# A change to a kernel

A Trainium2 kernel in raw Bass. Each change is traced through the code before it is run; then its result is given, and at the end why.

## The inputs

From the reference program:

~~~python
D_MODEL = 2048
BATCH = 1
SEQ = 512
DEPTH = 1
HEAD_DIM = 64
D_RWKV = 1024
D_FOX = D_MODEL - D_RWKV
H_RWKV = D_RWKV // HEAD_DIM
H_FOX = D_FOX // HEAD_DIM
D_DECAY_LORA = 64
D_AAA_LORA = 64
D_GATE_LORA = 160
D_FF = 4 * D_MODEL
D_PLE = 256
Q_BLOCK = 128
NORM_EPS = 1e-6
GN_EPS = 64e-5
N_SHIFT = 3 * D_RWKV + D_DECAY_LORA + D_AAA_LORA + D_GATE_LORA
D_IN = N_SHIFT + 3 * D_FOX + H_FOX
RWKV_SPLITS = [D_RWKV, 2 * D_RWKV, 3 * D_RWKV, 3 * D_RWKV + D_DECAY_LORA, 3 * D_RWKV + D_DECAY_LORA + D_AAA_LORA]
FOX_SPLITS = [D_FOX, 2 * D_FOX, 3 * D_FOX]
kernel_name = "hybrid_rwkv7_fox_parallel_heads"
_drawn_inputs = setup_inputs
def setup_inputs(seed: int = 0) -> dict:
    key = jax.random.key(seed)
    ks = jax.random.split(key, 32)
    f32 = jnp.float32
    def nrm(k, shape, scale):
        return jax.random.normal(k, shape, f32) * scale
    L = DEPTH
    return {
        "x": nrm(ks[0], (BATCH, SEQ, D_MODEL), 1.0),
        "p": nrm(ks[1], (DEPTH, BATCH, SEQ, D_PLE), 1.0),
        "norm_mix": 1.0 + nrm(ks[2], (L, D_MODEL), 0.02),
        "w_in": nrm(ks[3], (L, D_MODEL, D_IN), D_MODEL ** -0.5),
        "mu_shift": 0.5 + nrm(ks[4], (L, N_SHIFT), 0.1),
        "w0": nrm(ks[5], (L, D_RWKV), 0.5),
        "w2": nrm(ks[6], (L, D_DECAY_LORA, D_RWKV), D_DECAY_LORA ** -0.5),
        "a0": nrm(ks[7], (L, D_RWKV), 0.1),
        "a2": nrm(ks[8], (L, D_AAA_LORA, D_RWKV), D_AAA_LORA ** -0.5),
        "g2": nrm(ks[9], (L, D_GATE_LORA, D_RWKV), D_GATE_LORA ** -0.5),
        "k_k": 0.85 + nrm(ks[10], (L, D_RWKV), 0.02),
        "k_a": 1.0 + nrm(ks[11], (L, D_RWKV), 0.02),
        "r_k": nrm(ks[12], (L, H_RWKV, HEAD_DIM), 0.1),
        "gn_w": 1.0 + nrm(ks[13], (L, D_RWKV), 0.02),
        "gn_b": nrm(ks[14], (L, D_RWKV), 0.02),
        "b_f": 3.0 + nrm(ks[15], (L, H_FOX), 1.0),
        "q_norm": 1.0 + nrm(ks[16], (L, HEAD_DIM), 0.02),
        "k_norm": 1.0 + nrm(ks[17], (L, HEAD_DIM), 0.02),
        "w_out": nrm(ks[18], (L, D_MODEL, D_MODEL), D_MODEL ** -0.5),
        "norm_mlp": 1.0 + nrm(ks[19], (L, D_MODEL), 0.02),
        "w_ff1": nrm(ks[20], (L, D_MODEL, D_FF), D_MODEL ** -0.5),
        "w_ff2": nrm(ks[21], (L, D_FF, D_MODEL), D_FF ** -0.5),
        "norm_ple": 1.0 + nrm(ks[22], (L, D_MODEL), 0.02),
        "w_ple_gate": nrm(ks[23], (L, D_MODEL, D_MODEL), D_MODEL ** -0.5),
        "w_ple_proj": nrm(ks[24], (L, D_PLE, D_MODEL), D_PLE ** -0.5),
        "norm_final": 1.0 + nrm(ks[25], (D_MODEL,), 0.02),
    }
def setup_inputs(seed=0):
    import zlib
    import numpy as np
    out = dict(_drawn_inputs(seed))
    spreads = {}
    factors = {'norm_mix': 3.358,
     'a0': 2.994,
     'k_k': 200.0,
     'k_a': 5.58,
     'gn_w': 58.112,
     'gn_b': 62.768,
     'q_norm': 32.492,
     'k_norm': 37.654,
     'norm_mlp': 11.604,
     'norm_ple': 200.0,
     'norm_final': 20.369,
     'p': 8.0,
     'w_ple_gate': 8.0,
     'w_ple_proj': 8.0}
    for name, (base, spread) in spreads.items():
        noise = np.random.default_rng([zlib.crc32(name.encode()), seed]).standard_normal(out[name].shape)
        drawn = base * np.exp(spread * noise) if base else spread * noise
        out[name] = __import__('jax').numpy.asarray(drawn.astype(out[name].dtype))
    for name, factor in factors.items():
        out[name] = (out[name] * factor).astype(out[name].dtype)
    return out
~~~

## The kernel

This version passes the check below. Parts that the changes do not touch are left out, as marked.

~~~python
import numpy as np
from contextlib import ExitStack
import concourse.bass as bass
from concourse import mybir
F32 = mybir.dt.float32
F32R = mybir.dt.float32r
ALU = mybir.AluOpType
ACT = mybir.ActivationFunctionType
AX = mybir.AxisListType
P = 128
D = 2048
T = 512
KT = D // P
HD = 64
DR = 1024
NPAIR = DR // P
FF = 4 * D
FG = FF // D
DPLE = 256
C = 64
NC = T // C
N_SHIFT = 3 * DR + 64 + 64 + 160
EPS = 1e-6
GN_EPS = 64e-5
UK = KT // 2
NEG = -1e30
Z_TILES = 50
Z_PAIR = 6
Z_COLUMNS = (DR, 0, 2 * DR, N_SHIFT, N_SHIFT + DR, N_SHIFT + 2 * DR)
C_ID, C_ONE, C_MASK, C_LVL = 0, 128, 256, 384
C_BLK, C_HEAD, C_HEADT, C_CAUS = 768, 896, 898, 1026
C_EYE2, C_RESET = 1154, 1218
C_SPREAD = C_RESET + T
C_COLS = C_SPREAD + 4 * P
# ... lines 35 to 56 left out
def build(nc, x, p, norm_mix, w_in, mu_shift, w0, w2, a0, a2, g2, k_k, k_a, r_k, gn_w, gn_b, b_f, q_norm,
# ... lines 58 to 60 left out
    def sg(name):
        if name not in sems:
            sems[name] = ctx.enter_context(nc.semaphore(name))
        return sems[name]
    def sb(name, shape, where, dt=F32):
        n = 4
        for s in shape[1:]:
            n *= s
        t = nc.alloc_sbuf_tensor_at(name, shape, dt, offset=where[0])
        where[0] += (n + 63) // 64 * 64
        return t
# ... lines 72 to 91 left out
    def const(c, n, parts=slice(0, P)):
        return cst[parts, c:c + n]
    ident, ones, eye2 = const(C_ID, P), const(C_ONE, P), const(C_EYE2, C)
    head_of = const(C_HEAD, 2)
    acc = [nc.alloc_psum_tensor(f"acc{i}", [P, T], F32) for i in range(2)]
    bank = [nc.alloc_psum_tensor(f"bank{i}", [P, T], F32) for i in range(6)]
    def dram(name, shape):
        return nc.dram_tensor(name, shape, F32, kind="Internal").ap()
    z_d = dram("z_d", (Z_TILES, P, T))
    zo_d = dram("zo_d", (48, T))
    h_d = dram("h_d", (KT, P, T))
    ab_d = dram("ab_d", (NC, P, NPAIR, 4, C))
    v_d = dram("v_d", (NC, P, NPAIR, C))
    bonus_d = dram("bonus_d", (NPAIR, P, T))
    fox_d = dram("fox_d", (NPAIR, P, T))
# ... lines 107 to 114 left out
    N_PAR = len(rows) + 4 + 2
    def pc(name, i=0):
        return par[:, bass.ds(col[name] + i, 1)]
    def flat(a):
        if len(a.shape) == 3:
            a = a.rearrange("a h d -> a (h d)")
        return a.rearrange("(a n) -> a n", a=1) if len(a.shape) == 1 else a
    def w_view(w):
        return w.rearrange("a (k p) n -> p (a k) n", p=P)
# ... lines 124 to 150 left out
    t2 = sb("t2", [P, T], at)
    ab = sb("ab", [P, NC, 4, C], at)
    bon = sb("bon", [P, T], at)
    cq = sb("cq", [P, T // P, 16], at)
# ... lines 155 to 212 left out
    N_CLEAR = len(diagonals)
    H = NPAIR // 2
    gbank = [bank[0:4], acc + bank[4:6]]
    pairs = [slice(g * H, (g + 1) * H) for g in range(2)]
    def flat2(t):
        return t.rearrange("p a t -> p (a t)")
    def m3(b, n=NPAIR):
        return b.rearrange("p (n t) -> p n t", n=n)
    def half(g, k, parts=slice(0, P)):
        return m3(gbank[g][k][parts, 0:H * C], H)
# ... lines 223 to 225 left out
    sgb = sb("sgb", [32, T], keep)
    ec = sb("ec", [P, NPAIR, NC], keep)
    assert side_end <= h_end - 3 * 2048 - 256 - 2048, side_end - h_end
    assert keep[0] <= h_end and at[0] <= h_end - 3 * 2048 - 256 - 2048, (at[0], h_end)
# ... lines 230 to 235 left out
    NB = 4
# ... lines 237 to 254 left out
    Z_ODD = 2
    M_OUT = Z_TILES
    M_FF = M_OUT + KT
    M_GATE = M_FF + FG * 2 * KT
    M_END = M_GATE + KT
    logit_banks = [bank[2][:, 0:P], bank[2][:, P:3 * P], bank[3][:, 0:3 * P], bank[4][:, :]]
    prob_banks = [bank[0][:, :], bank[5][:, P:], bank[2][:, 0:2 * P], bank[5][:, 0:P]]
    with nc.Block() as block:
        @block.sync
        def _(sp):
            def unit(slot, src, n):
                sp.wait_ge(sg("w_split"), n + 1)
                sp.dma_start(w_raw[:, slot, :, :], src).then_inc(sg(f"w_landed{slot}"), 16)
            def stream(view, row, column, m, tiles, outer=0):
                with sp.Fori(0, tiles // 2) as i:
                    for b in range(2):
                        for s in range(2):
                            unit(s, view[:, row + s * UK:row + (s + 1) * UK, bass.ds(i * (2 * P) + (column + b * P), P)],
                                 i * 4 + outer + Z_ODD + 2 * m + 2 * b + s)
# ... lines 274 to 294 left out
            def pair_units(i, m, t):
                for s in range(2):
                    unit(s, w_in_v[:, s * UK:(s + 1) * UK, bass.ds(i * P + (Z_COLUMNS[t] + (m - 2) // Z_PAIR * P), P)],
                         i * (2 * Z_PAIR) + (Z_ODD + 2 * m + s))
            def load_pair(i):
# ... lines 300 to 304 left out
                for t, dst in enumerate((kin, rin, vin, qin, k_in)):
                    dst = dst[:, 1:] if t < 3 else dst[:, :]
                    sp.dma_start(dst, z_d[bass.ds(i * Z_PAIR + (2 + t), 1), :, :].rearrange("a p t -> (a p) t")).then_inc(sg("side_landed"), 16)
                sp.dma_start(wa_in[0:64, :], w2[0, :, bass.ds(i * P, P)]).then_inc(sg("side_landed"), 16)
# ... lines 309 to 312 left out
            def load_fox_v(i):
                sp.wait_ge(sg("ev_free1"), i * 48 + 80)
                sp.dma_start(v_in[:, :], z_d[bass.ds(i * Z_PAIR + 7, 1), :, :].rearrange("a p t -> (a p) t")).then_inc(sg("fv_landed"), 16)
# ... lines 316 to 340 left out
            def load_chunk(b, n, j=0):
                chunk = bass.ds(j * 2 + n, 1)
                a, be, ka, v, ar = loads[b]
                for hf in range(2):
                    ph = slice(hf * HD, (hf + 1) * HD)
                    for dst, kind in ((a, 0), (be, 2), (ka, 3)):
                        sp.dma_start(dst[ph, :, hf, :], ab_d[chunk, ph, :, kind, :].rearrange("a p n t -> (a p) n t")).then_inc(sg(f"chunk_landed{b}"), 16)
                    sp.dma_start(v[ph, :, hf, :], v_d[chunk, ph, :, :].rearrange("a p n t -> (a p) n t")).then_inc(sg(f"chunk_landed{b}"), 16)
                sp.dma_start(ar[:, :, :, :], ab_d[chunk, :, :, 0:2, :].rearrange("a p n k t -> (a p) n k t")).then_inc(sg(f"chunk_landed{b}"), 16)
# ... lines 350 to 352 left out
            for k in range(4):
                sp.dma_start(yb[:, 2 * k:2 * k + 2, :], bonus_d[2 * k:2 * k + 2, :, :].rearrange("n p t -> p n t")).then_inc(sg("output_landed"), 16)
            sp.dma_start(g2a[:, :], g2[0, 0:P, :]).then_inc(sg("output_landed"), 16)
            sp.dma_start(g2b[:, :], g2[0, P:P + 32, :]).then_inc(sg("output_landed"), 16)
            with sp.Fori(0, NC // 2 - 1) as j:
                for b in range(2):
                    sp.wait_ge(sg("y_multiplied"), j * 4 + (2 * b + 4))
                    load_chunk(b, b + 2, j)
            sp.wait_ge(sg("y_taken"), 2 * NC + 2)
            sp.wait_ge(sg("state_ready"), 2 * NC + 2)
            sp.wait_ge(sg("state_bd_ready_a"), 2 * NC + 2)
            sp.wait_ge(sg("state_bd_ready_b"), 2 * NC + 2)
            sp.dma_start(spread4[:, :, :], consts[0:8, C_SPREAD:C_SPREAD + 4 * P].rearrange("p (s n) -> p s n", s=4)).then_inc(sg("output_landed"), 16)
            for k in range(4):
                sp.dma_start(yf[:, 2 * k:2 * k + 2, :], fox_d[2 * k:2 * k + 2, :, :].rearrange("n p t -> p n t")).then_inc(sg("output_landed"), 16)
            for k in range(4):
                if k == 2:
# ... lines 370 to 374 left out
            with sp.Fori(0, FG) as g:
                for view, m0, row, cc in ((ff1_v, 0, 0, D), (ff2_v, KT, KT, 0)):
                    with sp.Fori(0, KT // 2) as i:
                        for b in range(2):
                            for s in range(2):
                                r0 = s * UK
                                src = (view[:, r0:r0 + UK, bass.ds(g * D + i * (2 * P) + b * P, P)] if cc else
                                       view[:, bass.ds(g * KT + r0, UK), bass.ds(i * (2 * P) + b * P, P)])
                                unit(s, src, g * (4 * KT) + i * 4 + (Z_ODD + 2 * (M_FF + m0) + 2 * b + s))
            def gate_units(n, i=0):
                for s in range(2):
                    unit(s, gate_v[:, s * UK:(s + 1) * UK, bass.ds(i * (2 * P) + n * P, P)], i * 4 + (Z_ODD + 2 * (M_GATE + n) + s))
# ... lines 387 to 389 left out
            def ple_weights(b, c0, n):
                sp.wait_ge(sg("ple_split"), n + 1)
                sp.dma_start(pw[:, b, :, :], ple_v[:, :, bass.ds(c0, P)]).then_inc(sg(f"ple_landed{b}"), 16)
# ... lines 393 to 407 left out
        def _(pe):
# ... lines 409 to 414 left out
            def gemm(dst, hi, lo, n, width=P, ready=None, beside=None):
                for s in range(2):
                    pe.wait_ge(sg("w_split"), n + s + 3)
                    for k in range(UK):
                        kt = s * UK + k
                        if ready is not None and k == 0:
                            pe.wait_ge(sg("operand_split"), ready + (UK if s == 0 else KT))
                        wh, wl = w_hi[:, s, k, 0:width], w_lo[:, s, k, 0:width]
                        mm(dst, wh, hi[:, kt, :], start=kt == 0, stop=False)
# ... lines 424 to 429 left out
            def tiles(m, count, hi, lo, ready=None, outer=0, after=None):
                with pe.Fori(0, count // 2) as i:
                    for b in range(2):
                        pe.wait_ge(sg("acc_taken"), i * 2 + outer + (m + b + 1))
                        gemm(acc[b][:, :], hi, lo, i * 4 + outer * 2 + (Z_ODD + 2 * m + 2 * b), ready=ready)
                        if after:
                            after(i, b)
            def spread_sumsq(n):
                pe.wait_ge(sg("squares_summed"), 2 + KT * (n + 1))
                mm(bank[3][:, :], ones, sumsq[:, :], start=True, stop=True).then_inc(sg("sumsq_spread"), 1)
# ... lines 440 to 456 left out
            def pair_tiles(i, m, beside):
                for t in range(Z_PAIR):
                    pe.wait_ge(sg("acc_taken"), i * Z_PAIR + (m + t + 1))
                    gemm(acc[t % 2][:, :], a_hi, a_lo, i * (2 * Z_PAIR) + (Z_ODD + 2 * (m + t)), beside=lambda u: beside(i, 2 * t + u))
            def once(i, at):
                if at == 8:
                    pe.wait_ge(sg("f_cumulated"), 1)
                    for q in range(T // P):
                        last = mm(bank[0][:, q * 16:(q + 1) * 16], f1[:, q * P:(q + 1) * P], ident[0:16, 0:16], start=True, stop=True)
                    last.then_inc(sg("c_transposed"), 1)
            def logits(i, k):
                ph = slice(k * HD, (k + 1) * HD)
                for q, dst in enumerate(logit_banks):
                    mm(dst, qh[ph, q * P:(q + 1) * P], kh[ph, 0:(q + 1) * P], start=True, stop=True).then_inc(sg("logits_done"), 1)
            def transpose_probs(i, k):
                pe.wait_ge(sg("probs_ready"), i * 2 + (k + 1))
                for j, dst in enumerate(prob_banks):
                    for q in range(j, T // P):
                        last = nc.tensor.transpose(dst[:, (q - j) * P:(q - j + 1) * P], pr[:, q, j * P:(j + 1) * P], ident)
                last.then_inc(sg("probs_t_done"), 1)
            def weigh_values(i, k):
                ph = slice(k * HD, (k + 1) * HD)
                pe.wait_ge(sg("probs_t_taken"), i * 2 + (k + 1))
                for j in range(T // P):
                    last = mm(bank[1][ph, j * P:], vtm[:, j, ph], prt[:, j, j * P:], start=j == 0, stop=j == T // P - 1)
                last.then_inc(sg("heads_done"), 1)
            def side(i, at):
                if at == 2:
                    pe.wait_ge(sg("side_landed"), i * 144 + 144)
                    pe.wait_ge(sg("fox_taken"), i + 1)
                    mm(bank[0][:, :], wa_in[0:64, :], tx[0:64, :], start=True, stop=True)
                    mm(bank[1][:, :], wa_in[64:128, :], tx[64:128, :], start=True, stop=True).then_inc(sg("lora_multiplied"), 1)
                    pe.wait_ge(sg("k_squares_ready"), i + 1)
                    pe.wait_ge(sg("qk_squares_ready"), i * 2 + 2)
                    for q in range(T // P):
                        for n, src in enumerate((t1[:, :], sq[:, 0, :], sq[:, 1, :])):
                            last = mm(bank[5][:, 6 * q + 2 * n:6 * q + 2 * n + 2], src[:, q * P:(q + 1) * P], head_of, start=True, stop=True)
                    last.then_inc(sg("head_sums_done"), 1)
                if at == 3.5:
                    pe.wait_ge(sg("head_inverse_ready"), i + 1)
                    for q in range(T // P):
                        last = mm(bank[5][0:6, q * P:(q + 1) * P], hr[:, 6 * q:6 * q + 6], ident, start=True, stop=True)
                    last.then_inc(sg("head_rows_done"), 1)
                if at == 4.5:
                    pe.wait_ge(sg("head_rows_ready"), i + 1)
                    for n in range(3):
                        last = mm(bank[2 + n][:, :], spread[:, n, :], hrt[0:6, :], start=True, stop=True)
                    last.then_inc(sg("head_spread"), 1)
                if at == 5:
                    pe.wait_ge(sg("fv_landed"), i * 16 + 16)
                    for q in range(T // P):
                        last = nc.tensor.transpose(bank[0][:, q * P:(q + 1) * P], v_in[:, q * P:(q + 1) * P], ident)
                    last.then_inc(sg("fv_done"), 1)
                if at == 6:
                    pe.wait_ge(sg("qk_ready"), i * 3 + 3)
                    logits(i, 0)
                if at == 8:
                    pe.wait_ge(sg("rk_ready"), i + 1)
                    mm(bank[1][:, :], const(C_BLK, P), t2[:, :], start=True, stop=True).then_inc(sg("bonus_summed"), 1)
                    pe.wait_ge(sg("fv_ready"), i + 1)
                    transpose_probs(i, 0)
                if at == 9:
                    pe.wait_ge(sg("bonus_taken"), i + 1)
                    weigh_values(i, 0)
                    logits(i, 1)
                if at == 11:
                    transpose_probs(i, 1)
                if at == 12:
                    weigh_values(i, 1)
            pair_tiles(0, 2, once)
            with pe.Fori(0, NPAIR - 1) as i:
                pair_tiles(i, 2 + Z_PAIR, side)
            for at in (2, 3.5, 4.5, 5, 6, 8, 9, 11, 12):
                side(NPAIR - 1, at)
            pe.wait_ge(sg("diagonals_cleared"), N_CLEAR)
            pe.wait_ge(sg("fox_taken"), NPAIR + 1)
            def each(g, dst, lhs, rhs, sem):
                for n in range(H):
                    last = mm(m3(dst, H)[:, n, :], lhs(g * H + n), rhs(g * H + n), start=True, stop=True)
                last.then_inc(sg(sem), 1)
            def chunk(j, b):
                abd, bbd, kbd, vbd, ars = loads[b]
                def wait(name, g, n, k):
                    pe.wait_ge(sg(name), j * (4 * n) + (2 * (b * n + k) - 1 + g))
                pe.wait_ge(sg(f"chunk_landed{b}"), 144 * j + 144)
                for k, src in enumerate((bbd, kbd)):
                    for g in range(2):
                        each(g, gbank[g][k][:, :], lambda n: flat2(src[:, n, :, :]), lambda n: flat2(ars[:, n, :, :]), "products_done")
                for k, src, free in ((2, bbd, "state_ready"), (3, kbd, "y_taken"), (0, vbd, "products_ready")):
                    for g in range(2):
                        if k:
                            wait(free, g, 1, 1)
                        else:
                            wait(free, g, 2, 1)
                        for n in range(H):
                            last = nc.tensor.transpose(gbank[g][k][:, n * P:(n + 1) * P], flat2(src[:, g * H + n, :, :]), ident)
                        last.then_inc(sg("transposes_done"), 1)
                for g in range(2):
                    wait("products_ready", g, 2, 2)
                    wait("x_bd_ready", g, 6, 1)
                    each(g, gbank[g][1][:, 0:H * C], lambda n: flat2(xbd[:, n, :, :]), lambda n: eye2, "xt0_done")
                for lv in range(1, 6):
                    for g in range(2):
                        wait("n_ready", g, 5, lv)
                        wait("xt_ready", g, 5, lv)
                        each(g, gbank[g][1][:, 0:H * C], lambda n: flat2(nbd[:, lv % 2, n, :, :]), lambda n: xt[:, n, :], "pt_done")
                    for g in range(2):
                        if lv == 1:
                            wait("transposes_taken", g, 3, 1)
                        wait("pt_ready_a", g, 5, lv)
                        wait("pt_ready_b", g, 5, lv)
                        each(g, gbank[g][2][:, 0:H * C], lambda n: flat2(ptbd[:, n, :, :]), lambda n: xs[:, n, :], "dx_done")
                    if lv < 5:
                        for g in range(2):
                            if lv == 1:
                                wait("transposes_taken", g, 3, 2)
                            wait("x_bd_ready", g, 6, lv)
                            each(g, gbank[g][3][:, 0:H * C], lambda n: flat2(xbd[:, n, :, :]), lambda n: pt[:, n, :], "dxt_done")
                for g in range(2):
                    wait("m_ready", g, 1, 1)
                    wait("v_stacked", g, 1, 1)
                    wait("state_ready", g, 1, 1)
                    for n in range(g * H, (g + 1) * H):
                        o = half(g, 0)[:, n % H, :]
                        mm(o, flat2(abd[:, n, :, :]), st[:, n, :], start=True, stop=False)
                        last = mm(o, flat2(mbd[:, n, :, :]), vst[:, n, :], start=False, stop=True)
                    last.then_inc(sg("r_done"), 1)
                for g in range(2):
                    wait("r_ready", g, 1, 1)
                    wait("x_bd_ready", g, 6, 6)
                    each(g, gbank[g][1][:, 0:H * C], lambda n: flat2(xbd[:, n, :, :]), lambda n: rr[:, n, :], "sa_done")
                for g in range(2):
                    wait("sa_ready_a", g, 1, 1)
                    wait("sa_ready_b", g, 1, 1)
                    for n in range(g * H, (g + 1) * H):
                        o = half(g, 2)[:, n % H, :]
                        mm(o, bt[:, n, :], sa[:, n, :], start=True, stop=False)
                        last = mm(o, ktm[:, n, :], vst[:, n, :], start=False, stop=True)
                    last.then_inc(sg("s_done"), 1)
                for g in range(2):
                    wait("state_bd_ready_a", g, 1, 1)
                    wait("state_bd_ready_b", g, 1, 1)
                    for n in range(g * H, (g + 1) * H):
                        o = half(g, 3)[:, n % H, :]
                        mm(o, flat2(stbd[:, n, :, :]), ars[:, n, 1, :], start=True, stop=False)
                        mm(o, flat2(sabd[:, n, :, :]), gb[:, n, 1, :], start=False, stop=False)
                        last = mm(o, vt[:, n, :], gk[:, n, 1, :], start=False, stop=True)
                    last.then_inc(sg("y_multiplied"), 1)
            with pe.Fori(0, NC // 2) as j:
                for b in range(2):
                    chunk(j, b)
            pe.wait_ge(sg("output_landed"), 16 * 11)
            pe.wait_ge(sg("y_taken"), 2 * NC + 2)
            for i in range(NPAIR // NB):
                for n in range(NB):
                    if i:
                        pe.wait_ge(sg("y_scaled"), NB * (i - 1) + n + 1)
                    mm(bank[n][:, :], const(C_BLK, P), y_all[:, NB * i + n, :], start=True, stop=True).then_inc(sg("mean_done"), 1)
                def gate(n):
                    if i:
                        pe.wait_ge(sg("y_finished"), NB * (i - 1) + n + 1)
                    f = slice((NB * i + n) * P, (NB * i + n + 1) * P)
                    mm(gate_banks[n][:, :], g2a[:, f], sga[:, :], start=True, stop=False)
                    mm(gate_banks[n][:, :], g2b[:, f], sgb[:, :], start=False, stop=True).then_inc(sg("gates_done"), 1)
                for n in range(NB - 1):
                    gate(n)
                if i:
                    pe.wait_ge(sg("y_finished"), NB * i)
                for n in range(NB):
                    pe.wait_ge(sg("y_squares_ready"), NB * i + n + 1)
                    for q in range(T // P):
                        last = mm(bank[5][:, 8 * q + 2 * n:8 * q + 2 * n + 2], squares[n][:, q * P:(q + 1) * P], head_of, start=True, stop=True)
                last.then_inc(sg("head_sums_done"), 1)
                pe.wait_ge(sg("head_inverse_ready"), NPAIR + i + 1)
                for q in range(T // P):
                    last = mm(bank[5][0:8, q * P:(q + 1) * P], hr[:, 8 * q:8 * q + 8], ident, start=True, stop=True)
                last.then_inc(sg("head_rows_done"), 1)
                pe.wait_ge(sg("head_rows_ready"), NPAIR + i + 1)
                for n in range(NB):
                    mm(bank[n][:, :], spread4[:, n, :], hrt[:, :], start=True, stop=True).then_inc(sg("head_spread"), 1)
                gate(NB - 1)
            pe.wait_ge(sg("operand_split"), 2 * KT)
            tiles(M_OUT, KT, a_hi, a_lo)
            spread_sumsq(1)
            with pe.Fori(0, FG) as g:
                tiles(M_FF, KT, b_hi, b_lo, ready=2 * KT, outer=g * (2 * KT))
                tiles(M_FF + KT, KT, a_hi, a_lo, ready=g * KT + 3 * KT, outer=g * (2 * KT))
            spread_sumsq(2)
            pe.wait_ge(sg("p_landed"), 16)
            for k in range(2):
                for q in range(T // P):
                    last = nc.tensor.transpose(bank[k][:, q * P:(q + 1) * P], p_in[:, q, k * P:(k + 1) * P], ident)
            last.then_inc(sg("p_transposed"), 1)
            pe.wait_ge(sg("p_split"), 1)
            def embed(i, b):
                pe.wait_ge(sg("ple_split"), 2 * i + b + 3)
                pe.wait_ge(sg("ple_taken"), 2 * i + b + 1)
                for k in range(2):
                    mm(bank[b][:, :], pw_hi[:, b, k, :], p_hi[:, k, :], start=k == 0, stop=False)
                    mm(bank[b][:, :], pw_hi[:, b, k, :], p_lo[:, k, :], start=False, stop=False)
                    last = mm(bank[b][:, :], pw_lo[:, b, k, :], p_hi[:, k, :], start=False, stop=k == 1)
                last.then_inc(sg("ple_done"), 1)
            tiles(M_GATE, KT, b_hi, b_lo, ready=(3 + FG) * KT, after=embed)
            spread_sumsq(3)
            with pe.Fori(0, KT // 2) as i:
                for b in range(2):
                    pe.wait_ge(sg("final_ready"), 2 * i + b + 1)
                    pe.wait_ge(sg("out_ready"), 2 * i + b + 1)
                    for q in range(T // P):
                        last = nc.tensor.transpose(bank[4 + b][:, q * P:(q + 1) * P], hn[:, b, q * P:(q + 1) * P], ident)
                    last.then_inc(sg("final_transposed"), 1)
        @block.scalar
        def _(act):
            act.sem_inc(sg("xt_taken"), 2)
            act.sem_inc(sg("y_taken"), 2)
            act.sem_inc(sg("state_bd_ready_a"), 2)
            act.sem_inc(sg("fox_taken"), 1)
            act.sem_inc(sg("fox_stored"), 16)
            act.sem_inc(sg("features_stored"), 48)
            act.sem_inc(sg("out_ready"), 2)
            A = nc.scalar.activation
            def settled():
                act.sem_inc(sg("act_waits_taken"), 1)
            def hi_unit(s, i, m, outer=0, a_turn=2):
                act.wait_ge(sg(f"w_landed{s}"), i * (16 * a_turn) + outer * 16 + 16 * (m + 3))
                act.wait_ge(sg("unit_done"), i * (2 * a_turn) + outer * 2 + (Z_ODD + 2 * m + s + 1))
                A(w_hi[:, s, :, :], w_raw[:, s, :, :], ACT.Copy).then_inc(sg("w_hi_ready"), 1)
            def next_units(i, m, outer=0):
                for s in range(2):
                    hi_unit(s, i, m + 1, outer)
            def fold(hi, gain, f, n, b, gains=True):
                act.wait_ge(sg("h_ready"), n + 1)
                if gains:
                    A(hi[:, bass.ds(f, 1), :], h[:, bass.ds(f, 1), :], ACT.Copy, scale=pc(gain, f)).then_inc(sg("operand_hi_ready"), 1)
                act.wait_ge(sg("squares_summed"), n + 1)
                settled()
                A(sq[:, b:b + 1, :], h[:, bass.ds(f, 1), :], ACT.Square).then_inc(sg("squares_ready"), 1)
            def root(n):
                act.wait_ge(sg("mean_square_ready"), n + 1)
                A(tmp[:, :], tmp[:, :], ACT.Sqrt).then_inc(sg("rms_ready"), 1)
            act.wait_ge(sg("parameters_transposed"), 1)
            A(par[:, :], bank[0][:, 0:160], ACT.Copy).then_inc(sg("parameters_ready"), 1)
            act.wait_ge(sg("parameters_ready"), 1)
            with act.Fori(0, KT // 2) as i:
                for b in range(2):
                    act.wait_ge(sg("x_transposed"), 2 * i + b + 3)
                    settled()
                    A(h[:, bass.ds(2 * i + b, 1), :], bank[1 + b][:, :].rearrange("p (a t) -> p a t", a=1), ACT.Copy).then_inc(sg("h_ready"), 1)
                    act.wait_ge(sg("h_ready"), 2 * i + b + 1)
                    act.sem_inc(sg("xt_taken"), 1)
                    fold(a_hi, "norm_mix", 2 * i + b, 2 * i + b, b)
            for s in range(2):
                act.wait_ge(sg(f"w_landed{s}"), 32)
                act.wait_ge(sg("unit_done"), s + 1)
                A(w_hi[:, s, :, 0:48], w_raw[:, s, :, 0:48], ACT.Copy).then_inc(sg("w_hi_ready"), 1)
            next_units(0, -1)
            root(0)
            def stage(m, count, outer=0, body=None, peel=False):
                with act.Fori(0, count // 2) as i:
                    for b in range(2):
                        next_units(i, m + b, outer)
                        if body:
                            body(i, b)
            stage(0, 2)
            def pair_tiles(i, m, beside):
                for t in range(Z_PAIR):
                    for s in range(2):
                        hi_unit(s, i, m + t + 1, a_turn=Z_PAIR)
                        beside(i, 2 * t + s + 1)
            def once(i, at):
                if at == 5:
                    act.wait_ge(sg("lora_shifted"), 1)
                    A(tx[0:64, :], t1[0:64, :], ACT.Tanh)
                    A(tx[64:128, :], t1[64:128, :], ACT.Copy)
                    act.wait_ge(sg("lora_shifted"), 2)
                    A(sga[:, :], t2[:, :], ACT.Sigmoid)
                    act.wait_ge(sg("lora_shifted"), 3)
                    A(sgb[:, :], ks[0:32, :], ACT.Sigmoid).then_inc(sg("lora_features_ready"), 1)
                if at == 6:
                    act.wait_ge(sg("f_prepared"), 1)
                    A(f2[:, :], f2[:, :], ACT.Exp, scale=-1.0).then_inc(sg("f_exp"), 1)
                    act.wait_ge(sg("f_exp"), 1)
                    A(f2[:, :], f2[:, :], ACT.Ln, bias=cst[0:16, C_ONE:C_ONE + 1]).then_inc(sg("f_log"), 1)
                if at == 8:
                    act.wait_ge(sg("c_ready"), 1)
                    act.dma_start(c_d, f3[:, :]).then_inc(sg("c_stored"), 16)
                    act.wait_ge(sg("c_transposed"), 1)
                    A(cq[:, :, :], bank[0][:, 0:64].rearrange("p (q n) -> p q n", q=4), ACT.Copy).then_inc(sg("cq_ready"), 1)
            def exps(i, k):
                for q in range(T // P):
                    act.wait_ge(sg("logits_max_ready"), i * 8 + (4 * k + q + 1))
                    w = pr[:, q, 0:(q + 1) * P]
                    A(w, w, ACT.Exp, bias=nmx[:, q:q + 1], accum_out=rsum[:, q:q + 1]).then_inc(sg("exp_ready"), 1)
            def normalize(i, k):
                act.wait_ge(sg("sums_inverted"), i * 2 + (k + 1))
                for q in range(T // P):
                    w = pr[:, q, 0:(q + 1) * P]
                    last = A(w, w, ACT.Copy, scale=rinv[:, q:q + 1])
                last.then_inc(sg("probs_ready"), 1)
            def take_probs(i, k):
                act.wait_ge(sg("probs_t_done"), i * 2 + (k + 1))
                if k:
                    act.wait_ge(sg("heads_done"), i * 2 + 1)
                for j, src in enumerate(prob_banks):
                    last = A(prt[:, j, j * P:], src, ACT.Copy)
                last.then_inc(sg("probs_t_taken"), 1)
            def side(i, at):
                if at == 1:
                    act.wait_ge(sg("side_landed"), i * 144 + 144)
# ... lines 766 to 781 left out
                if at == 4:
                    act.wait_ge(sg("exps_ready"), i * 3 + 1)
                    settled()
                    A(ec[:, bass.ds(i, 1), :], e_in[:, :].rearrange("p (a c t) -> p a c t", a=1, c=NC)[:, :, :, C - 1], ACT.Copy).then_inc(sg("ends_ready"), 1)
                if at == 5:
                    act.wait_ge(sg("fv_done"), i + 1)
# ... lines 788 to 794 left out
                if at == 9:
                    act.wait_ge(sg("features_made"), i + 1)
                    act.dma_start(ab_d[:, :, bass.ds(i, 1), :, :].rearrange("c p a k t -> p c (a k t)"), ab[:, :, :, :].rearrange("p c k t -> p c (k t)")).then_inc(sg("features_stored"), 16)
                    act.dma_start(v_d[:, :, bass.ds(i, 1), :].rearrange("c p a t -> p c (a t)"), vs[:, :].rearrange("p (c t) -> p c t", c=NC)).then_inc(sg("features_stored"), 16)
                    act.dma_start(bonus_d[bass.ds(i, 1), :, :].rearrange("a p t -> (a p) t"), bon[:, :]).then_inc(sg("features_stored"), 16)
                    exps(i, 1)
# ... lines 801 to 815 left out
            def chunk(j, b):
                def wait(name, g, n, k):
                    act.wait_ge(sg(name), j * (4 * n) + (2 * (b * n + k) - 1 + g))
                lo = slice(0, HD)
                def transposed(k):
                    dst = (bt, ktm, vt)[k]
                    for g in range(2):
                        wait("transposes_done", g, 3, k + 1)
                        A(dst[:, pairs[g], :], m3(gbank[g][(2, 3, 0)[k]][:, :], H), ACT.Copy).then_inc(sg("transposes_taken"), 1)
                def x_on_diagonal(g):
                    A(xbd[0:HD, pairs[g], 0, :], xs[0:HD, pairs[g], :], ACT.Copy)
                    A(xbd[HD:P, pairs[g], 1, :], xs[HD:P, pairs[g], :], ACT.Copy).then_inc(sg("x_bd_ready"), 1)
                for g in range(2):
                    wait("x_ready", g, 6, 1)
                    x_on_diagonal(g)
                transposed(0)
                for lv in range(1, 6):
                    for g in range(2):
                        wait("pt_done", g, 5, lv)
                        A(ptbd[lo, pairs[g], 0, :], half(g, 1, lo), ACT.Copy)
                        A(pt[lo, pairs[g], :], half(g, 1, lo), ACT.Copy).then_inc(sg("pt_ready_a"), 1)
                    if lv < 3:
                        transposed(lv)
                    for g in range(2):
                        wait("x_ready", g, 6, lv + 1)
                        if lv < 5:
                            wait("dxt_done", g, 4, lv)
                        x_on_diagonal(g)
                for g in range(2):
                    wait("sa_done", g, 1, 1)
                    wait("y_multiplied", g, 1, 1)
                    A(sabd[lo, pairs[g], 0, :], half(g, 1, lo), ACT.Copy)
                    A(sa[lo, pairs[g], :], half(g, 1, lo), ACT.Copy).then_inc(sg("sa_ready_a"), 1)
                for g in range(2):
                    wait("y_multiplied", g, 1, 2)
                    settled()
                    A(y_all[:, pairs[g], bass.ds(j * (2 * C) + b * C, C)], half(g, 3), ACT.Copy).then_inc(sg("y_taken"), 1)
                    wait("state_ready", g, 1, 2)
                    A(stbd[lo, pairs[g], 0, :], st[lo, pairs[g], :], ACT.Copy).then_inc(sg("state_bd_ready_a"), 1)
            with act.Fori(0, NC // 2) as j:
                for b in range(2):
                    chunk(j, b)
            for i in range(NPAIR // NB):
# ... lines 859 to 865 left out
                if i == 0:
                    act.wait_ge(sg("output_landed"), 16 * 11)
                for n in range(NB):
                    A(a_hi[:, NPAIR + NB * i + n, :], yf[:, NB * i + n, :], ACT.Copy).then_inc(sg("operand_hi_ready"), 1)
# ... lines 870 to 877 left out
            def hidden(g):
                def body(i, b):
                    act.wait_ge(sg("relu_squared"), 2 * i + g * KT + (b + 1))
                    settled()
                    A(a_hi[:, bass.ds(2 * i + b, 1), :], sq[:, b:b + 1, :], ACT.Copy).then_inc(sg("operand_hi_ready"), 1)
                return body
# ... lines 884 to 894 left out
            def gated(i, b):
                act.wait_ge(sg("gate_scaled"), 2 * i + (b + 1))
                A(gt[:, b, :], ev[:, b, :], ACT.Sigmoid).then_inc(sg("gate_ready"), 1)
                fold(None, None, 2 * i + b, 2 * i + (b + 3 * KT), b, gains=False)
            def ple_units(i, b):
                act.wait_ge(sg(f"ple_landed{b}"), i * 16 + 16)
                act.wait_ge(sg("ple_done"), i * 2 + b + 1)
                A(pw_hi[:, b, :, :], pw[:, b, :, :], ACT.Copy).then_inc(sg("ple_hi_ready"), 1)
# ... lines 903 to 920 left out
        def _(dve):
            V = nc.vector
# ... lines 923 to 926 left out
            def then(ins):
                ins.then_inc(sg("dve_chain"), 1)
                chain[0] += 1
                dve.wait_ge(sg("dve_chain"), chain[0] + (chain[1] * chain[2] if chain[2] else 0))
            def chained(i, steps):
                chain[1], chain[2] = i, steps
                return chain[0] + steps
            def unchained(turns, end):
                assert end == chain[0], f"steps a turn: {chain[0] - end + chain[2]}"
                chain[0] += chain[2] * (turns - 1)
                chain[1], chain[2] = 0, 0
            def lo_unit(s, n, width=P):
                dve.wait_ge(sg("w_hi_ready"), n + 1)
                V.tensor_tensor(w_lo[:, s, :, 0:width], w_raw[:, s, :, 0:width], w_hi[:, s, :, 0:width].bitcast(F32),
                                ALU.subtract).then_inc(sg("w_split"), 1)
            def next_units(i, m, outer=0):
                for s in range(2):
                    lo_unit(s, i * 4 + outer * 2 + (Z_ODD + 2 * (m + 1) + s))
            def fold(hi, lo, gain, f, n):
                dve.wait_ge(sg("operand_hi_ready"), n + 1)
                V.scalar_tensor_tensor(lo[:, bass.ds(f, 1), :], h[:, bass.ds(f, 1), :], pc(gain, f), hi[:, bass.ds(f, 1), :].bitcast(F32),
                                       ALU.mult, ALU.subtract).then_inc(sg("operand_split"), 1)
            def invert_rms(n):
                dve.wait_ge(sg("sumsq_spread"), n + 1)
                V.tensor_scalar(tmp[:, :], bank[3][:, :], 1.0 / D, EPS, ALU.mult, ALU.add).then_inc(sg("mean_square_ready"), 1)
                dve.wait_ge(sg("rms_ready"), n + 1)
                then(V.reciprocal(rstd[:, :], tmp[:, :]))
            def stage(m, count, outer=0, body=None):
                with dve.Fori(0, count // 2) as i:
                    for b in range(2):
                        next_units(i, m + b, outer)
                        dve.wait_ge(sg("unit_done"), i * 4 + outer * 2 + (2 + Z_ODD + 2 * (m + b + 1)))
                        body(i, b)
# ... lines 960 to 969 left out
            def project(i, b):
                for part in range(2):
                    dve.wait_ge(sg(f"ev_free{part}"), 16)
                V.tensor_tensor(ev[:, b, :], acc[b][:, :], rstd[:, :], ALU.mult).then_inc(sg("acc_taken"), 1)
            stage(0, 2, body=project)
            def pair_tiles(i, m, beside):
                for t in range(Z_PAIR):
                    b = t % 2
                    for s in range(2):
                        lo_unit(s, i * (2 * Z_PAIR) + (Z_ODD + 2 * (m + t + 1) + s))
                        if s:
                            dve.wait_ge(sg("unit_done"), i * (2 * Z_PAIR) + (2 + Z_ODD + 2 * (m + t + 1)))
                            dve.wait_ge(sg(f"ev_free{b}"), i * 48 + 16 * ((m + t) // 2 + 1))
                            V.tensor_tensor(ev[:, b, :], acc[b][:, :], rstd[:, :], ALU.mult).then_inc(sg("acc_taken"), 1)
                        beside(i, 2 * t + s + 1)
            def shift(dst, src, mu, parts=P):
                then(V.tensor_tensor(dif[0:parts, :], src[0:parts, 0:T], src[0:parts, 1:], ALU.subtract))
                return V.scalar_tensor_tensor(dst, dif[0:parts, :], mu[0:parts, :], src[0:parts, 1:], ALU.mult, ALU.add)
# ... lines 988 to 1013 left out
            def by_chunk(t):
                return t[:, :].rearrange("p (c t) -> p c t", c=NC)
            def logits(i, k):
                for q, src in enumerate(logit_banks):
                    w = (q + 1) * P
                    dve.wait_ge(sg("logits_done"), i * 8 + (4 * k + max(q, 1) + 1))
                    if k and q == 0:
                        dve.wait_ge(sg("probs_t_done"), i * 2 + 1)
                    then(V.scalar_tensor_tensor(pr[:, q, 0:w], src, cq[:, q, bass.ds(i * 2 + k, 1)], ncb[:, k, 0:w], ALU.add, ALU.add))
                    then(V.tensor_tensor(pr[:, q, q * P:w], pr[:, q, q * P:w], const(C_CAUS, P), ALU.add))
                    then(V.reduce_max(mx[:, q:q + 1], pr[:, q, 0:w], AX.X))
                    V.tensor_scalar(nmx[:, q:q + 1], mx[:, q:q + 1], -1.0, None, ALU.mult).then_inc(sg("logits_max_ready"), 1)
            def invert_sums(i, k):
                dve.wait_ge(sg("exp_ready"), i * 8 + (4 * k + 4))
                V.reciprocal(rinv[:, :], rsum[:, :]).then_inc(sg("sums_inverted"), 1)
# ... lines 1029 to 1084 left out
            for at in range(1, 13):
                side(NPAIR - 1, at)
            dve.sem_inc(sg("state_ready"), 2)
            dve.sem_inc(sg("state_bd_ready_b"), 2)
            def chunk(j, b):
                def wait(name, g, n, k):
                    dve.wait_ge(sg(name), j * (4 * n) + (2 * (b * n + k) - 1 + g))
                hi = slice(HD, P)
                def masked(g, dst, k):
                    wait("products_done", g, 2, k + 1)
                    V.tensor_tensor(dst[:, pairs[g], :, :].rearrange("p n a t -> p n (a t)"), m3(gbank[g][k][:, :], H),
                                    const(C_MASK, P)[:, None, :].broadcast_to([P, H, P]), ALU.mult).then_inc(sg("products_ready"), 1)
                for g in range(2):
                    masked(g, gb, 0)
                    wait("products_ready", g, 2, 1)
                    then(V.tensor_tensor(xs[:, pairs[g], :], gb[:, pairs[g], 0, :], const(C_LVL, C)[:, None, :].broadcast_to([P, H, C]), ALU.mult))
                    V.tensor_tensor(xs[:, pairs[g], :], xs[:, pairs[g], :], eye2[:, None, :].broadcast_to([P, H, C]), ALU.add).then_inc(sg("x_ready"), 1)
                for g in range(2):
                    masked(g, gk, 1)
                for g in range(2):
                    wait("xt0_done", g, 1, 1)
                    V.tensor_copy(xt[:, pairs[g], :], half(g, 1)).then_inc(sg("xt_ready"), 1)
                for lv in range(1, 6):
                    for g in range(2):
                        wait("pt_done", g, 5, lv)
                        V.tensor_copy(ptbd[hi, pairs[g], 1, :], half(g, 1, hi))
                        V.tensor_copy(pt[hi, pairs[g], :], half(g, 1, hi)).then_inc(sg("pt_ready_b"), 1)
                    for g in range(2):
                        wait("dx_done", g, 5, lv)
                        wait("x_bd_ready", g, 6, lv)
                        wait("x_ready", g, 6, lv)
                        V.tensor_tensor(xs[:, pairs[g], :], xs[:, pairs[g], :], half(g, 2), ALU.add).then_inc(sg("x_ready"), 1)
                    if lv < 5:
                        for g in range(2):
                            wait("dxt_done", g, 4, lv)
                            wait("xt_ready", g, 5, lv)
                            V.tensor_tensor(xt[:, pairs[g], :], xt[:, pairs[g], :], half(g, 3), ALU.add).then_inc(sg("xt_ready"), 1)
                for g in range(2):
                    wait("r_done", g, 1, 1)
                    V.tensor_copy(rr[:, pairs[g], :], half(g, 0)).then_inc(sg("r_ready"), 1)
                for g in range(2):
                    wait("sa_done", g, 1, 1)
                    V.tensor_copy(sabd[hi, pairs[g], 1, :], half(g, 1, hi))
                    V.tensor_copy(sa[hi, pairs[g], :], half(g, 1, hi)).then_inc(sg("sa_ready_b"), 1)
                for g in range(2):
                    wait("s_done", g, 1, 1)
                    then(V.tensor_tensor(sn[:, pairs[g], :], st[:, pairs[g], :], half(g, 2), ALU.add))
                    wait("state_bd_ready_a", g, 1, 1)
                    V.tensor_tensor(st[:, pairs[g], :], sn[:, pairs[g], :], ec[:, pairs[g], bass.ds(j * 2 + b, 1)].broadcast_to([P, H, C]),
                                    ALU.mult).then_inc(sg("state_ready"), 1)
                for g in range(2):
                    wait("y_multiplied", g, 1, 2)
                    wait("state_ready", g, 1, 2)
                    V.tensor_copy(stbd[hi, pairs[g], 1, :], st[hi, pairs[g], :]).then_inc(sg("state_bd_ready_b"), 1)
            dve.wait_ge(sg("diagonals_cleared"), N_CLEAR)
            dve.wait_ge(sg("fox_stored"), 16 * NPAIR + 16)
            with dve.Fori(0, NC // 2) as j:
                end = chained(j, 8)
                for b in range(2):
                    chunk(j, b)
            unchained(NC // 2, end)
            dve.wait_ge(sg("state_bd_ready_b"), 2 * NC + 2)
            for i in range(NPAIR // NB):
                for n in range(NB):
# ... lines 1149 to 1173 left out
            def grow(i, b, n):
                V.tensor_tensor(h[:, bass.ds(2 * i + b, 1), :], h[:, bass.ds(2 * i + b, 1), :], acc[b][:, :].rearrange("p (a t) -> p a t", a=1),
                                ALU.add).then_inc(sg("acc_taken"), 1)
            def grown(hi, lo, gain, n_h, n_op, n_acc):
                def body(i, b):
                    grow(i, b, None)
                    dve.wait_ge(sg("acc_taken"), 2 * i + (n_acc + b + 3))
                    dve.sem_inc(sg("h_ready"), 1)
                    fold(hi, lo, gain, 2 * i + b, 2 * i + (b + n_op))
                return body
# ... lines 1184 to 1186 left out
            def hidden(g):
                def body(i, b):
                    V.scalar_tensor_tensor(ev[:, b, :], acc[b][:, :], 0.0, rstd[:, :], ALU.max, ALU.mult).then_inc(sg("acc_taken"), 1)
                    dve.wait_ge(sg("acc_taken"), 2 * i + g * (2 * KT) + (M_FF + b + 3))
                    V.tensor_tensor(sq[:, b, :], ev[:, b, :], ev[:, b, :], ALU.mult).then_inc(sg("relu_squared"), 1)
                    dve.wait_ge(sg("operand_hi_ready"), 2 * i + g * KT + (b + 3 * KT + 1))
                    V.tensor_tensor(a_lo[:, bass.ds(2 * i + b, 1), :], sq[:, b:b + 1, :], a_hi[:, bass.ds(2 * i + b, 1), :].bitcast(F32),
                                    ALU.subtract).then_inc(sg("operand_split"), 1)
                return body
# ... lines 1196 to 1203 left out
            def ple_unit(n, b):
                dve.wait_ge(sg("ple_hi_ready"), n + 1)
                V.tensor_tensor(pw_lo[:, b, :, :], pw[:, b, :, :], pw_hi[:, b, :, :].bitcast(F32), ALU.subtract).then_inc(sg("ple_split"), 1)
            def gated(i, b):
                n = 2 * i + b
                dve.wait_ge(sg("unit_done"), i * 4 + (2 + Z_ODD + 2 * (M_GATE + b + 1)))
                V.tensor_tensor(ev[:, b, :], acc[b][:, :], rstd[:, :], ALU.mult).then_inc(sg("acc_taken"), 1)
                dve.wait_ge(sg("acc_taken"), 2 * i + (M_GATE + b + 3))
                dve.sem_inc(sg("gate_scaled"), 1)
                dve.wait_ge(sg("gate_ready"), n + 1)
                dve.wait_ge(sg("ple_done"), n + 3)
                V.tensor_tensor(gt[:, b, :], gt[:, b, :], bank[b][:, :], ALU.mult).then_inc(sg("ple_taken"), 1)
                dve.wait_ge(sg("ple_taken"), n + 3)
                V.tensor_tensor(h[:, bass.ds(n, 1), :], h[:, bass.ds(n, 1), :], gt[:, b:b + 1, :], ALU.add).then_inc(sg("h_ready"), 1)
# ... lines 1218 to 1236 left out
        def _(pool):
            G = nc.gpsimd
            pool.sem_inc(sg("squares_summed"), 2)
            G.memset(prow[:, :, :], 0.0).then_inc(sg("rows_cleared"), 1)
            def sums(n):
                if n:
                    pool.wait_ge(sg("sumsq_spread"), n)
                G.memset(sumsq[:, :], 0.0).then_inc(sg("sumsq_cleared"), 1)
                pool.wait_ge(sg("sumsq_cleared"), n + 1)
                with pool.Fori(0, KT // 2) as i:
                    for b in range(2):
                        pool.wait_ge(sg("squares_ready"), 2 * i + (n * KT + b + 1))
                        G.tensor_tensor(sumsq[:, :], sumsq[:, :], sq[:, b, :], ALU.add).then_inc(sg("squares_summed"), 1)
                        pool.wait_ge(sg("squares_summed"), 2 * i + (n * KT + b + 3))
# ... lines 1251 to 1272 left out
            def chunk(j, b):
                def wait(name, g, n, k):
                    pool.wait_ge(sg(name), j * (4 * n) + (2 * (b * n + k) - 1 + g))
                def level(lv):
                    for g in range(2):
                        if lv > 2:
                            wait("pt_done", g, 5, lv - 2)
                        else:
                            wait("products_ready", g, 2, 1)
                        for ph, a in halves:
                            last = G.tensor_tensor(nbd[ph, lv % 2, pairs[g], a, :], gb[ph, pairs[g], 0, :],
                                                   const(C_LVL + lv * C, C, ph)[:, None, :].broadcast_to([64, H, C]), ALU.mult)
                        last.then_inc(sg("n_ready"), 1)
                level(1)
                level(2)
                for g in range(2):
                    wait("products_ready", g, 2, 2)
                    pool.sem_inc(sg("pool_waits_taken"), 1)
                    for ph, a in halves:
                        last = G.tensor_copy(mbd[ph, pairs[g], a, :], gk[ph, pairs[g], 0, :])
                    last.then_inc(sg("m_ready"), 1)
                level(3)
                level(4)
                for g in range(2):
                    wait("transposes_taken", g, 3, 3)
                    pool.sem_inc(sg("pool_waits_taken"), 1)
                    for ph, a in halves:
                        last = G.tensor_copy(vst[ph, pairs[g], :], vt[ph, pairs[g], a * C:(a + 1) * C])
                    last.then_inc(sg("v_stacked"), 1)
                level(5)
            with pool.Fori(0, NC // 2) as j:
                for b in range(2):
                    chunk(j, b)
            pool.wait_ge(sg("n_ready"), 10 * NC)
            for n in (1, 2, 3):
                sums(n)
    ctx.close()
_INS = ["x", "p", "norm_mix", "w_in", "mu_shift", "w0", "w2", "a0", "a2", "g2", "k_k", "k_a", "r_k", "gn_w", "gn_b",
        "b_f", "q_norm", "k_norm", "w_out", "norm_mlp", "w_ff1", "w_ff2", "norm_ple", "w_ple_gate", "w_ple_proj",
        "norm_final"]
def kernel(**inputs):
# ... lines 1314 to 1317 left out
    for name in _INS + ["consts"]:
        a = constants() if name == "consts" else np.ascontiguousarray(inputs[name])
        arrays[f"in_{name}"] = a
        args.append(nc.dram_tensor(f"in_{name}", a.shape, mybir.dt.from_np(a.dtype), kind="ExternalInput").ap())
    args.append(nc.dram_tensor("out", (1, T, D), F32, kind="ExternalOutput").ap())
# ... lines 1323 to 1326 left out
~~~

## The check

Each version is built for the chip and then run in the instruction-level simulator with its race detector on. The run must end, and the outputs must be finite and agree with the reference within bounds. A version can fail by a data race, a semaphore race, a deadlock, NaN or inf, wrong values, a read of memory that it has not written, or a refusal by the build. The simulator fills memory that was never written with NaN and refuses most reads of bytes that still belong to an earlier tile. The race detector takes semaphore waits and drains, with what follows from them, as order. Queue order serves between TensorE's matmuls and transposes, except in the row-tile case below; on another engine it does not order a compute instruction's write after an earlier compute instruction's read, whatever the distance. It also counts as data races, when nothing orders them, two engines on one PSUM bank and 32-partition quadrant, reads included; two matmuls from different row tiles of one tiling mode into one bank and quadrant; and two Pool instructions in which different Q7 cores both read or both write the same 16 partitions, the cores being counted from each operand's start partition. A wait on an engine's compute instruction covers its earlier compute instructions. Most reads of SBUF or PSUM bytes last written under another tensor's name are refused, padding included.

## Change 1, to the kernel above

~~~diff
--- before.py
+++ after.py
@@ -605,7 +605,7 @@
             with pe.Fori(0, NC // 2) as j:
                 for b in range(2):
                     chunk(j, b)
-            pe.wait_ge(sg("output_landed"), 16 * 11)
+            pe.wait_ge(sg("output_landed"), 16 * 6)
             pe.wait_ge(sg("y_taken"), 2 * NC + 2)
             for i in range(NPAIR // NB):
                 for n in range(NB):
@@ -632,6 +632,7 @@
                     last = mm(bank[5][0:8, q * P:(q + 1) * P], hr[:, 8 * q:8 * q + 8], ident, start=True, stop=True)
                 last.then_inc(sg("head_rows_done"), 1)
                 pe.wait_ge(sg("head_rows_ready"), NPAIR + i + 1)
+                pe.wait_ge(sg("output_landed"), 16 * 11)
                 for n in range(NB):
                     mm(bank[n][:, :], spread4[:, n, :], hrt[:, :], start=True, stop=True).then_inc(sg("head_spread"), 1)
                 gate(NB - 1)
~~~

### Trace

1. Hunk 1: before the output section, PE's wait on `output_landed` falls from `16 * 11` (176) to `16 * 6` (96); the following `y_taken` wait stays. Hunk 2: inside the `i` loop, after `head_rows_ready`, PE waits for 176 before the `spread4` matmuls into `bank[0..3]`. Involved: `g2a`, `g2b`, `spread4`, the DMAs to `yb` and `yf`, and the banks reused from the chunk loop.

2. Which increments exist? Before its chunk loop SP issues four loads `yb[:, 2 * k:2 * k + 2, :]`, then `g2a` and `g2b`: six DMAs, 96 in all. After that loop SP issues `spread4` and four `yf` loads: five more, 80, giving 176. Each is 16 increments on one shared semaphore. So 96 is the sum of the first batch and 176 the sum of both.

3. Are the operands covered as intended? Means read `y_all` and `const(C_BLK, P)`, the gates read `g2a`, `g2b`, and `spread4` is read only after the new wait for 176. At i=0 and i=1 that wait stands before the first `spread4` matmul. If the 96 were met only by the first batch, every DMA operand of PE would have landed. No operand moves ahead of its nominal count.

4. Can the second batch contribute to 96? SP issues it after `y_taken`, `state_ready`, `state_bd_ready_a` and `state_bd_ready_b`, each at 2*8+2 = 18. None follows PE's new wait: PE's last `y_multiplied` precedes it, and ACT and DVE complete those counts without further PE work. Thus SP may issue `spread4` while PE is still before its 96 wait.

5. Does anything force the first six to be complete by then? The SP lines between them are `y_multiplied` waits and `load_chunk`, which increment `chunk_landed`. PE waits on `chunk_landed{b}`, not `output_landed`. The printed ACT, DVE and Pool chunk bodies do not wait on `output_landed` either; ACT's wait is for 176, after the loop. SP itself never waits for 96 before `spread4`.

6. Could same-queue issue supply that order? The Trainium skill's DMA page says completion is not FIFO per issuing engine, and a later DMA's engine completions can fill a count meant for an earlier one. Numerically, five first-batch DMAs give 80; `g2b` unfinished plus a finished `spread4` gives 96. PE then proceeds with `g2b` possibly unlanded. The wait is therefore ambiguous, however early the first batch usually finishes. The old 176 needed all eleven and had no such ambiguity.

7. What else did the old 176 order? Its second batch followed SP's `state_ready >= 18`, so it transitively put DVE's final `sn = st + half(g, 2)` reads before PE. For g=0 (`bank[2]`), ACT waits for this chunk's `state_ready` before the g=1 `y_taken` copy, so PE's `y_taken >= 18` still covers that read.

8. For g=1, `half(1, 2)` is `bank[4]`. ACT increments the final `y_taken` before it waits for g=1's `state_ready`, and PE's last `state_bd_ready` waits concern the previous chunk. DVE's last `bank[4]` read is consequently unordered with PE after the new wait. The means use `bank[0]` to `bank[3]` only. `gate(0)` to `gate(2)` write `gate_banks`, whose definition is left out; if one of them is `bank[4]`, a PSUM race also exists. That stays conditional.

9. Last-chunk banks for the means: `bank[0]` was read by the `rr` copy, ordered through `r_ready` and PE's `sa` matmuls; `bank[1]` through `sa_ready_a` and `sa_ready_b`; `bank[2]` by step 7; `bank[3]` by `y_taken`. These close without 176.

10. Deadlock from hunk 2? SP's second batch needs 18 on four semaphores, reached at the end of the chunk loop, independent of the output section. At i=1 the count remains 176 or more. The new wait closes without a cycle.

11. Weighing: the certain structural fault is the intermediate wait for 96 on a semaphore whose five later DMAs are ordered neither after the first six completions nor after that wait. It is met at PE's first changed instruction, before any gate write. A conditional `bank[4]` race ranks behind it. The forecast is a semaphore race.

Verdict before the run: it fails with a semaphore race (chance of passing: 8 in 100).

### Result

The version failed with a data race.

~~~text
PsumBankConflict: PSUM bank conflict (core 0): PE WRITE(bank4) and the earlier DVE READ(bank4) both use PSUM bank 6, partitions 0-31, and nothing orders them: the earlier instruction is DVE instruction #1153 and engine PE is only synchronized with DVE instructions through #1152.
Prior Instruction I-5879 : DVE TensorTensor wait:S[s_done]>=R[DVE_tmp_5668] out=[dt.float32@sn_145_set+256:[[512, 128], [1, 256]]] in=[dt.float32@st_128_set+256:[[512, 128], [1, 256]], dt.float32@bank4_set:[[512, 128], [1, 256]]] op=AluOpType.add  update:S[dve_chain]++1
Current Instruction I-2673 :  PE Matmult out=[dt.float32@bank4_set:[[512, 128], [1, 512]]] in=[dt.float32@sga_147_set:[[512, 128], [1, 512]], dt.float32@g2a_132_set:[[1024, 128], [1, 128]]] start_tensor_calc=True stop_tensor_calc=False tile_size=(128, 128) tile_position=(0, 0) 
~~~

## Trying a fix

Step 8 found it: PE's `gate` write to `bank4` lacks order after DVE #1153, the final `half(1, 2)` read. PE must wait for the final state counts, 18, restoring the old order. Steps 4 to 6's ambiguous 96 also needs an SP wait before `spread4`.

~~~diff
--- before.py
+++ after.py
@@ -363,4 +363,5 @@
             sp.wait_ge(sg("state_bd_ready_a"), 2 * NC + 2)
             sp.wait_ge(sg("state_bd_ready_b"), 2 * NC + 2)
+            sp.wait_ge(sg("output_landed"), 16 * 6)
             sp.dma_start(spread4[:, :, :], consts[0:8, C_SPREAD:C_SPREAD + 4 * P].rearrange("p (s n) -> p s n", s=4)).then_inc(sg("output_landed"), 16)
             for k in range(4):
@@ -607,4 +608,6 @@
                     chunk(j, b)
             pe.wait_ge(sg("output_landed"), 16 * 6)
+            pe.wait_ge(sg("state_bd_ready_a"), 2 * NC + 2)
+            pe.wait_ge(sg("state_bd_ready_b"), 2 * NC + 2)
             pe.wait_ge(sg("y_taken"), 2 * NC + 2)
             for i in range(NPAIR // NB):
~~~

Both final `state_bd_ready` counts follow `state_ready` 18, hence DVE's `bank4` read, and are reached without PE's output work. SP's wait for 96 places the last five loads' increments after the first six, which are already issued, so no cycle arises. The remaining risk is an order in the left-out output lines that relied on all eleven loads having landed; `spread4` and `yf` have later waits, so this weighs little. Chance of passing: 87 in 100.

The patched version passed the check.

The patched version passes, though it was not run on a chip. It cures the `bank[4]` race but adds more order than needed. Either new PE wait covers the DVE read, as would a wait for `state_ready` before the gates. Placed before the means, the two also order the means after the last state work, which the race does not ask for. "also needs an SP wait" is not shown: on a chip the order of the increments may make it superfluous.

## Why change 1 failed

The deciding rule, that two engines on one bank and quadrant need an order, is in the check and in the Trainium skill's PSUM page. Before the change, PE's 176 needed loads that SP issues only after `state_ready` reaches 18, so DVE's last read of `bank[4]` had finished. That page describes a collision error with wrong data for overlapping accesses, so a chip would be exposed too; the chip case is not run.

The trace in hindsight. Step 8 found the unordered `bank[4]` read but left it "conditional" on `gate_banks`. Printed code nearly closes it: the means occupy `bank[0]` to `bank[3]`, the head sums use `bank[5]`, and gates 0 to 2 are written between them and seem to be held for a read in left-out lines. Of eight banks that most likely leaves `acc[0]`, `acc[1]` and `bank[4]` for those three.

Step 5 set `chunk_landed` aside, and step 6 concluded "The wait is therefore ambiguous". Every chunk load of SP's loop is issued after `g2b`, on the same queue, and PE must see the full `chunk_landed` count before SP can reach 18. The DMA page says an increment lands only after every earlier write of that SDMA engine; with 32, 64 or 128 partitions the loads likely use all 16. On a chip the first six had then most likely landed before `spread4` was issued, and later increments ordered after the counted ones are safe. Within one ring a packet's write is otherwise not ordered after an earlier packet's write, so the argument rests on that strong order of the increment.

Step 11's "certain" is therefore too strong, and its ranking was wrong: the run reported the `bank[4]` race, not the semaphore race that was forecast. The patched version adds SP's wait for 96, so its pass does not test the point.

To carry over. When a wait is lowered or moved later, list the accesses, reads and writes, that it ordered through its producers' own waits, and for each buffer or PSUM bank used in the gap find the wait that covers the last conflicting access by another engine. If a bank list is unseen, count which banks are still free before calling the race conditional.
